# A change to a kernel

A Trainium2 kernel in raw Bass. Each change is traced through the code before it is run; then its result is given, and at the end why.

## The inputs

From the reference program:

~~~python
D_MODEL = 1024
BATCH = 1
SEQ = 256
DEPTH = 2
MIX_WIDTH = D_MODEL
RWKV_WIDTH = MIX_WIDTH // 2
HEAD_SIZE = 64
RWKV_HEADS = RWKV_WIDTH // HEAD_SIZE
DECAY_LORA = 64
AAA_LORA = 64
MV_LORA = 32
GATE_LORA = 128
RWKV_COLS = 3 * RWKV_WIDTH + DECAY_LORA + AAA_LORA + GATE_LORA
POOL_WIDTH = MIX_WIDTH - RWKV_WIDTH
POOL_WINDOWS = (2, 4, 8, 16)
POOL_GROUP = POOL_WIDTH // len(POOL_WINDOWS)
IN_COLS = RWKV_COLS + POOL_WIDTH
GN_EPS = 64e-5
NORM_EPS = 1e-6
N_KEYS = 128
N_EXPERTS = N_KEYS * N_KEYS
PEER_HEADS = 8
PEER_QDIM = 256
PEER_HALF = PEER_QDIM // 2
PEER_TOPK = 16
TOK_BLOCK = 128
N_A_LAYERS = DEPTH // 2
N_B_LAYERS = DEPTH - N_A_LAYERS
D_RNN = D_MODEL
LRU_HEADS = 4
LRU_BLOCK = D_RNN // LRU_HEADS
CONV_WIDTH = 4
LRU_C = 8.0
MLA_HEADS = 16
QK_NOPE = 64
QK_ROPE = 32
V_HEAD = 64
Q_LORA = 384
KV_LORA = 256
ROPE_THETA = 10000.0
Q_BLOCK = 128
ATTN_SCALE = 1.0 / math.sqrt(QK_NOPE + QK_ROPE)
N_EXPERTS_2 = N_KEYS * N_KEYS
PEER_HALF_2 = PEER_QDIM // 2
def setup_inputs(seed=0):
    out = dict(first_inputs(seed))
    for name, value in second_inputs(seed + 1).items():
        if name != "x":
            out[name + "_2"] = value
    return out
def setup_inputs(seed=0):
    import zlib
    import numpy as np
    out = dict(_drawn_inputs(seed))
    spreads = {}
    factors = {'ln1_g': 4.77,
     'w_up': 5.05,
     'a0': 3.014,
     'a_up': 3.254,
     'vres_down': 5.455,
     'vres_mu': 6.845,
     'vres_v0': 5.183,
     'vres_up': 5.301,
     'k_k': 43.416,
     'k_a': 4.692,
     'r_k': 3.383,
     'lnx_g': 23.485,
     'lnx_b': 21.514,
     'pool_scale': 5.471,
     'ln2_g': 3.833,
     'lnf_g': 3.636,
     'norm_mix_g_2': 2.712,
     'norm_ffn_g_2': 3.09,
     'lru_ba_2': 8.0,
     'lru_bx_2': 5.598,
     'kv_ada_b_2': 5.929,
     'kv_norm_g_2': 8.0,
     'mla_kv_latent_g_2': 7.328,
     'mla_q_latent_g_2': 8.0,
     'final_g_2': 7.761}
    for name, (base, spread) in spreads.items():
        noise = np.random.default_rng([zlib.crc32(name.encode()), seed]).standard_normal(out[name].shape)
        drawn = base * np.exp(spread * noise) if base else spread * noise
        out[name] = __import__('jax').numpy.asarray(drawn.astype(out[name].dtype))
    for name, factor in factors.items():
        out[name] = (out[name] * factor).astype(out[name].dtype)
    return out
~~~

## The kernel

This version passes the check below. Parts that the changes do not touch are left out, as marked.

~~~python
from contextlib import ExitStack, contextmanager
import numpy as np
import concourse.bass as bass
from concourse import mybir
F32 = mybir.dt.float32
F32R = mybir.dt.float32r
U32 = mybir.dt.uint32
I32 = mybir.dt.int32
ALU = mybir.AluOpType
ACT = mybir.ActivationFunctionType
AX = mybir.AxisListType
P = 128
T = 256
D = 1024
DC = D // P
TT = T // P
# ... lines 17 to 22 left out
KEYS = 128
EXPERTS = KEYS * KEYS
GN_EPS = 64e-5
EPS = 1e-6
# ... lines 27 to 58 left out
SEGS = {}
# ... lines 60 to 66 left out
        mix = [[("in0", 18), ("out0", 8)], [("in1", 19), ("out1", 8)],
               [("lin", 16), ("lout", 8)],
               [("dkv", 4), ("dq", 3), ("wo", 8)]][l]
# ... lines 70 to 72 left out
        for name, count in mix + [(f"q{l}", 16)]:
# ... lines 74 to 84 left out
TAKEN = {}
_e = 0
for _name in SEGS:
    TAKEN[_name] = _e
    if _name[0] != "v":
        _e += SEGS[_name][1]
TURNED = [6, 12, 18, 26]
FOLD_ORDER = [[], [0, 1, 2, 3, 4, 5], [0, 1, 2, 3, 4, 5], [6, 7, 0, 1, 2, 3, 4, 5]]
# ... lines 93 to 97 left out
AT_TAIL, IN_NORM = 2, [0, 3, 3, 4]
# ... lines 99 to 114 left out
NTH = {p: n for n, p in enumerate(PRODUCTS)}
# ... lines 116 to 122 left out
def tiles_in_loops(eng, first, count, body):
    k = 0
    while k < count and first + k < RAW:
        body(first + k, first + k, k, None)
        k += 1
    turns = (count - k) // 4
    if turns >= 2:
        with eng.Fori(0, turns) as i:
            for j in range(4):
                body(first + k + j + i * 4, first + k + j, k + j + i * 4, i)
        k += 4 * turns
    while k < count:
        body(first + k, first + k, k, None)
        k += 1
class Seen:
    def __init__(self, eng, chain):
        self.eng, self.chain_sem, self.base, self.here = eng, chain, {}, None
    def __call__(self, sem, k=1):
# ... lines 141 to 148 left out
    def skip(self, sem, k):
        if self.here is None:
            self.base[sem.name] = self.base.get(sem.name, 0) + k
        else:
            self.here[2][sem.name] = self.here[2].get(sem.name, 0) + k
    def link(self, ins, sem=None):
        sem = sem or self.chain_sem
        ins.then_inc(sem, 1)
        self(sem)
# ... lines 158 to 168 left out
def build(nc, x_in_dram, w_tiles, u_tiles, v_tiles, params, consts, lora, lru_w, mla_w, mla_uv, keys_t, pool_inv,
          positions, out):
    with ExitStack() as ctx:
        def sb(name, shape, dt=F32):
            return ctx.enter_context(nc.sbuf_tensor(name, shape, dt))
        def sem(name):
            return ctx.enter_context(nc.semaphore(name))
# ... lines 176 to 184 left out
        mods = sb("mods", [P, 48])
        mod_kv = sb("mod_kv", [P, 16])
        gain = sb("gain", [P, DC])
        c_act = sb("c_act", [P, 2, DC])
        acc = sb("acc", [P, D])
        v_first = sb("v_first", [P, G4, T])
# ... lines 191 to 196 stand in the diff
            return par[:, a:a + n]
        def carve(spec):
# ... lines 199 to 221 left out
        rk = carve([("A", quad), ("B", quad), ("zp", (4, T + 16)), ("rw", (15, T)), ("late", (3, D)), ("dec", quad),
                    ("d1", quad), ("Pinv", quad), ("Pprev", quad), ("kk", quad), ("kp", quad), ("tmp", quad),
                    ("Pc", quad), ("a", quad), ("gate", quad), ("K", quad), ("R", quad), ("bonus", quad), ("y", quad),
                    ("lora", (20, P)), ("masks", (NCONST, CH)), ("pa", (4, T + 16)), ("pb", (4, T + 16)),
                    ("inv", quad), ("omu", (16,)), ("hn", (3, 2 * HEADS))])
        wide = carve([("w", (DC, T))])["w"]
# ... lines 228 to 243 left out
        ml = carve([("w", (DC, T)), ("ck", (2, T)), ("krz", (2, T)), ("cq", (3, T)), ("uq", (48, P)),
                    ("uk", (16, P)), ("uv", (2, D)), ("late", (4, D)), ("kn", (DC, T)), ("kr", (T,)), ("qn", (DC, T)),
                    ("qr", (4, T)), ("cos", (T,)), ("sin", (T,)), ("ang", (T,)), ("v", (TT, D)), ("mbias", (TT, T)),
                    ("s", (2, 2, TT, T)), ("pT", (2, TT, T)), ("posi", (T,)), ("posf", (T,)), ("posq", (TT,)),
                    ("posqi", (TT,)), ("st", (4, 8)), ("sq", (3, T)), ("rinv", (T,))])
# ... lines 249 to 257 left out
        SC_SLOT = TK_SLOT - TT * 16 * P // T
        assert SC_SLOT > STEPS + PAIRS + 2 and TK_SLOT > TT * STEPS + 6
        tk = carve([("w", (DC, T)), ("keys", (16, P)), ("q", (16, T)), ("gap", (SC_SLOT * T - 8192,)),
# ... lines 261 to 268 stand in the diff
        flat_of = lambda a: arena[:, a:a + D]
        dve_bufs = [rk["late"][:, 1, :], rk["late"][:, 2, :], flat_of(at_pa), flat_of(at_pa + 4 * (T + 16))]
        first_accs = [quad_buf("a"), quad_buf("gate"), fold_bufs[1], fold_bufs[0], acc[:, :],
# ... lines 272 to 299 left out
        taken = sem("taken")
        par_in = sem("par_in")
        x_in = sem("x_in")
# ... lines 303 to 310 left out
        row_turned = sem("row_turned")
        mod_ready = sem("mod_ready")
        half_out = sem("half_out")
# ... lines 314 to 319 stand in the diff
        h_up = sem("h_up")
        h_split = sem("h_split")
        arena_free = sem("arena_free")
# ... lines 323 to 411 left out
        def _(sp):
# ... lines 413 to 419 left out
            for name, (first, count, source, s0) in SEGS.items():
                def load(n, j, k, i, name=name, source=source, s0=s0):
# ... lines 422 to 430 left out
                    elif source == "u":
                        src = u_tiles[bass.ds(s0 * KEYS + k, 1)].rearrange("a p n -> p (a n)")
                    else:
                        src = v_tiles[s0, :, bass.ds(k, 1), :].rearrange("p a n -> p (a n)")
# ... lines 435 to 462 left out
            for c in range(DC):
                sp.wait_ge(fin, c + 1)
                sp.dma_start(out[:, c, :], wide[:, c, :]).then_inc(out_done, 16)
            sp.wait_ge(out_done, 16 * DC)
        @block.gpsimd
        def _(pool):
            seen = Seen(pool, chains["pool"])
            def fetch_late(l):
                first, count = ADA[l]
                pool.wait_ge(gated, T // 8 * l)
                for t in range(count):
                    if t >= 2:
                        pool.wait_ge(late_folded, FOLDS_BEFORE[l] + t - 1)
                    tile = 8 * FOLD_ORDER[l][t // 8] + t % 8
# ... lines 477 to 483 stand in the diff
                    for h in (0, CH):
                        pool.dma_start(rk["masks"][h:h + CH], consts[h:h + CH, 0:NCONST, h:h + CH])\
# ... lines 486 to 489 left out
                else:
                    pool.dma_start(ml["posi"].bitcast(I32), positions[0:1, :].broadcast_to([P, T])).then_inc(pos_in, 16)
                    for tt in range(TT):
                        pool.dma_start(ml["posqi"][:, tt:tt + 1].bitcast(I32),
                                       positions[0:1, tt * P:(tt + 1) * P].rearrange("a p -> p a")).then_inc(pos_in, 16)
# ... lines 495 to 497 left out
                pool.wait_ge(h_split, DC * HSPLIT[f"ffn{l}"])
# ... lines 499 to 502 left out
        def _(act):
            seen = Seen(act, chains["act"])
            def upper(n, j, i, name):
                early = (FIRST if name == "in0" else FIRST + 16) // RAW
                turn = (j // RAW + 1 + early) if i is None else i + (j // RAW + 1 + early)
                act.wait_ge(loaded[j % RAW], turn * 16)
                if j >= SPL:
                    act.wait_ge(tile_used, n - SPL + 1)
                act.copy(t_hi[:, j % SPL, :], raw[:, j % RAW, :]).then_inc(hi_done, 1)
            def ahead(name):
# ... lines 513 to 521 stand in the diff
                    upper(n, j, i, name)
                    take_out(k, j % 2).then_inc(taken, 1)
                tiles_in_loops(act, first + 2, count - 2, step)
                for k in (count - 2, count - 1):
                    act.wait_ge(tile_used, first + k + 1)
                    take_out(k, (first + k) % 2).then_inc(taken, 1)
                    if then:
# ... lines 529 to 538 stand in the diff
            def split_upper(ready):
                for c in range(DC):
                    seen(ready)
                    act.copy(h_hi[:, c, :], wide[:, c, :]).then_inc(h_up, 1)
            def rwkv(l):
# ... lines 544 to 548 left out
                def beside(p):
                    if p + s == 1:
                        act.wait_ge(taken, got + 1)
                        act.activation(rw[0:64, 12, :], rw[0:64, 12, :], ACT.Tanh).then_inc(lora_in, 1)
                    if p + s == 2:
                        act.wait_ge(taken, got + 2)
                        act.activation(rw[:, 13, :], rw[:, 13, :], ACT.Sigmoid).then_inc(lora_in, 1)
                    if 1 <= p <= 4:
                        g = p - 1
                        act.wait_ge(taken, got + s + p)
# ... lines 559 to 561 left out
                    if p == 3:
                        seen(lora_mm)
                        for g in range(G4):
                            ins = act.activation(rk["dec"][:, g, :], quarter(2, g), ACT.Sigmoid,
                                                 bias=pcol(f"w0{l}")[:, g:g + 1])
                        ins.then_inc(dec_out, 1)
                    elif p == 4:
                        for g in range(G4):
                            ins = act.activation(rk["a"][:, g, :], quarter(4, g), ACT.Sigmoid,
                                                 bias=pcol(f"a0{l}")[:, g:g + 1])
                        seen.link(ins, a_out)
                    elif p == 5:
                        for g in range(G4):
                            ins = act.activation(rk["kp"][:, g, :], rk["a"][:, g, :], ACT.Identity, bias=gain[:, g:g + 1],
                                                 scale=k_a[:, g:g + 1])
                        ins.then_inc(kp_in, 1)
                    elif p == 6:
                        if l:
                            seen(vres_mm)
                            for g in range(G4):
                                ins = act.activation(rk["R"][:, g, :], quarter(2, g), ACT.Sigmoid,
                                                     bias=pcol("vres_v0")[:, g:g + 1])
# ... lines 584 to 714 left out
            def attention():
# ... lines 716 to 739 left out
                for k in range(3):
# ... lines 741 to 743 left out
                    act.copy(ml["cq"][:, k, :], ps[:, (first + k) % 2, 0:T]).then_inc(taken, 1)
# ... lines 745 to 764 left out
                for j in range(AH // 2):
# ... lines 766 to 769 left out
                    for h in (2 * j, 2 * j + 1):
                        if h + 2 < AH:
                            exps(h + 2)
# ... lines 773 to 789 stand in the diff
                def distances(m):
                    if m >= 2:
# ... lines 792 to 796 left out
                def weights(m):
# ... lines 798 to 800 left out
                    for q in range(4):
                        t = 8 * m + 4 + q
                        ins = act.activation(hot_cols[m % 2][:, 4 + q, :], away[:, m % 2, q, :], ACT.Relu, bias=sel[:, 2, t:t + 1],
                                             scale=minus_w[:, 4 * m + q:4 * m + q + 1])
# ... lines 805 to 814 left out
            def peer(l):
# ... lines 816 to 823 left out
                def gelu(k, i, b):
                    act.activation(act_slot(k, i), by_quads(ps[:, b, 0:T]), ACT.Gelu).then_inc(taken, 1)
# ... lines 826 to 838 left out
                act.wait_ge(sel_ready, TT * (l + 1))
# ... lines 840 to 857 left out
                act.wait_ge(tile_used, first + KEYS)
                for tt in range(TT):
# ... lines 860 to 865 stand in the diff
                if l == 3:
                    modulate_for("kv", "dkv")
                    attention()
                else:
                    modulate_for(f"mix{l}", ("in0", "in1", "lin")[l])
                    if l < 2:
# ... lines 872 to 881 stand in the diff
            seen = Seen(dve, chains["dve"])
            link = seen.link
            tts, ts, stt, cp = dve.tensor_tensor, dve.tensor_scalar, dve.scalar_tensor_tensor, dve.tensor_copy
            def lower(n, j, name):
                dve.wait_ge(hi_done, n + 1)
                tts(t_lo[:, j % SPL, :], raw[:, j % RAW, :], t_hi[:, j % SPL, :].bitcast(F32),
                    ALU.subtract).then_inc(lo_done, 1)
            def ahead(name):
                first = SEGS[name][0]
                lower(first, first, name)
                lower(first + 1, first + 1, name)
            def lowers(name):
                first, count = SEGS[name][:2]
# ... lines 895 to 901 stand in the diff
                for k in range(2, count):
                    lower(first + k, first + k, name)
                    take_out(k - 2, (first + k) % 2).then_inc(taken, 1)
# ... lines 905 to 916 stand in the diff
                link(add_bias(l, groups, bank), mod_ready)
            def fold_first(a, b):
                for k in range(a, b):
                    dve.wait_ge(loaded[k % RAW], 16 * (k // RAW + 1))
                    g, kc = divmod(k, 8)
                    into, c = first_accs[g], c_act[:, 0, kc:kc + 1]
                    if kc == 0:
                        link(ts(into, raw[:, k % RAW, :], c, None, ALU.mult), folded)
# ... lines 925 to 938 stand in the diff
                ahead("in0")
                modulated(mods[:, 0:8])
# ... lines 941 to 961 left out
            def fold_late(l, g, kc, i):
# ... lines 963 to 968 left out
                else:
                    ins = stt(into, buf, c, into, ALU.mult, ALU.add)
# ... lines 971 to 1013 stand in the diff
                    tts(h_lo[:, c, :], wide[:, c, :], h_hi[:, c, :].bitcast(F32), ALU.subtract).then_inc(h_split, 1)
            def rwkv(l):
# ... lines 1016 to 1022 left out
                flat = lambda b, h: b[:, 2 * h:2 * h + 2, :].rearrange("p g t -> p (g t)")
# ... lines 1024 to 1035 stand in the diff
                def reach(g):
                    return stt(tmp[:, g, :], r[:, g, :], pcol(f"r_k{l}")[:, g:g + 1], kp[:, g, :], ALU.mult, ALU.mult)
                def beside(p):
# ... lines 1039 to 1044 left out
                    elif p == 6:
                        seen(kp_in)
                        dve.wait_ge(taken, TAKEN[name] + s + 4)
                        link(tts(kp, kp, k_in, ALU.mult))
                    elif p == 7:
                        dve.wait_ge(taken, TAKEN[name] + s + 6)
                        reach(0)
                        reach(1)
                    elif p == 8:
                        dve.wait_ge(taken, TAKEN[name] + s + 8)
                        reach(2)
                        reach(3).then_inc(bonus_in, 1)
                    elif p == 9:
# ... lines 1058 to 1060 left out
                        cp(spread(rk["y"]), hn[:, 2, :].unsqueeze(2).broadcast_to([P, 2 * HEADS, CH])).then_inc(kk_inv, 1)
# ... lines 1062 to 1072 left out
                    elif p == 14:
                        tts(rk["B"], rk["B"], Pinv, ALU.mult)
                        if l:
                            seen(vres_out)
                            dve.wait_ge(taken, TAKEN[name] + s + 12)
# ... lines 1078 to 1082 left out
                        link(tts(rk["R"], r, Pc, ALU.mult))
                for k in range(count):
# ... lines 1085 to 1090 stand in the diff
                        stt(rw[:, m, 1:], ps[:, n % 2, 0:T - 1], mu[:, m:m + 1], rw[:, m, 1:], ALU.mult, ALU.add)\
                            .then_inc(taken, 1)
# ... lines 1093 to 1095 left out
                dve.wait_ge(taken, TAKEN[name] + count)
                if l == 0:
                    dve.wait_ge(row_turned, 4)
# ... lines 1099 to 1200 left out
                if l == 0:
                    dve.wait_ge(row_turned, 6)
# ... lines 1203 to 1205 left out
                for g in range(G4):
                    tts(wide[:, g, :], y[:, g, :], rk["gate"][:, g, :], ALU.mult).then_inc(mix_ready, 1)
                for c in range(G4):
                    seen(h_up)
                    tts(h_lo[:, c, :], wide[:, c, :], h_hi[:, c, :].bitcast(F32), ALU.subtract).then_inc(h_split, 1)
# ... lines 1211 to 1214 left out
            def lru():
# ... lines 1216 to 1219 left out
                def conv(c):
                    dve.wait_ge(taken, got + c + 1)
# ... lines 1222 to 1227 left out
                def one_less(half):
# ... lines 1229 to 1231 left out
                    stt(tau[:, some, :], lr["sq"][:, some, :], 1.0, tau[:, some, :], ALU.add, ALU.mult).then_inc(beta_in, 1)
# ... lines 1233 to 1236 left out
                    link(tts(ig[:, some, :], ig[:, some, :], xc[:, some, :], ALU.mult))
                def recur(c):
# ... lines 1239 to 1246 stand in the diff
                link(ts(sp[:, 2, :], pcol("lam"), -1.0, 0.0, ALU.mult, ALU.max))
                seen(sp_b)
                link(tts(sp[:, 2, :], sp[:, 2, :], sp[:, 1, :], ALU.add))
                ts(sp[:, 3, :], sp[:, 2, :], -8.0, None, ALU.mult)
                ts(sp[:, 4, :], sp[:, 2, :], 8.0, None, ALU.mult).then_inc(sp_c, 1)
                for k in range(count):
# ... lines 1253 to 1258 stand in the diff
                        inputs(0)
                    elif k == 9:
# ... lines 1261 to 1270 left out
                for c in range(DC):
                    seen(gelu_out)
                    tts(wide[:, c, :], lr["gate"][:, c, :], lr["hs"][:, c, :], ALU.mult).then_inc(mix_ready, 1)
                modulation(2, [3, 4, 5], 4, 6)
                split_lower()
            def attention():
# ... lines 1277 to 1281 left out
                def angle(dst, quarter, add):
# ... lines 1283 to 1287 left out
                    link(stt(dst, tmp[:, 1, :], -float(C3), dst, ALU.mult, ALU.add))
                    if add:
# ... lines 1290 to 1298 stand in the diff
                    link(dve.reciprocal(ml["rinv"], ml["rinv"]))
                    for c in range(n):
# ... lines 1301 to 1314 left out
                dve.wait_ge(taken, TAKEN["dkv"] + 4)
# ... lines 1316 to 1321 left out
                dve.wait_ge(taken, TAKEN["dq"] + 3)
# ... lines 1323 to 1484 left out
            def experts_out(l):
                name = f"v{l}"
                first = SEGS[name][0]
                g2 = mods[:, 40:48]
# ... lines 1489 to 1520 left out
                dve.wait_ge(tile_used, first + KEYS)
                for tt in range(TT):
# ... lines 1523 to 1568 stand in the diff
            mm = pe.matmul
            def products(name, a=0, b=None, fresh=False):
                first, count = SEGS[name][:2]
                def step(n, j, k, i, fresh=False):
                    pe.wait_ge(lo_done, n + 1)
                    if not (TAKEN[name] == 0 and i is None and k < 2):
                        pe.wait_ge(taken, k + (TAKEN[name] - 1))
                    o = ps[:, j % 2, 0:T]
                    hi = t_hi[:, j % SPL, :].rearrange("p (c m) -> p c m", c=DC)
                    lo = t_lo[:, j % SPL, :].rearrange("p (c m) -> p c m", c=DC)
                    for c in range(DC):
                        if fresh:
                            seen(h_split)
                        mm(o, hi[:, c, :], h_hi[:, c, :], start=(c == 0), stop=False)
                        mm(o, hi[:, c, :], h_lo[:, c, :], start=False, stop=False)
                        ins = mm(o, lo[:, c, :], h_hi[:, c, :], start=False, stop=(c == DC - 1))
                    ins.then_inc(tile_used, 1)
                if fresh and TAKEN[name] == 0:
                    step(first, first, 0, None, True)
                    step(first + 1, first + 1, 1, None)
                    a = 2
                elif fresh:
                    step(first, first, 0, None, True)
                    a = 1
                in_loops(pe, name, a, b or count, step)
            def column_sums(src, bank, g):
                for m in range(8):
                    ins = mm(ps[:, bank, 8 * g + m:8 * g + m + 1], src[:, m * P:(m + 1) * P], ones[:, 0:1],
                             start=True, stop=True)
                ins.then_inc(row_turned, 1)
# ... lines 1599 to 1613 stand in the diff
                             start=True, stop=True)
                return ins
# ... lines 1616 to 1622 left out
            def by_head(src, bank):
                wide_of = src.rearrange("p g t -> p (g t)").rearrange("p (a c) -> p a c", c=P)
                for g in range(G4):
                    for tt in range(TT):
                        ins = mm(ps[:, bank + g // 2, (g % 2) * T + tt * P:(g % 2) * T + (tt + 1) * P],
                                 wide_of[:, tt * G4 + g, :], ident, start=True, stop=True)
# ... lines 1629 to 1638 stand in the diff
                for m in range(4):
                    ins = mm(ps[:, 6 + m // 2, (m % 2) * T:(m % 2 + 1) * T], lw[:, 8 + m, :], rw[:, 13, :],
# ... lines 1641 to 1669 left out
                pe.wait_ge(taken, TAKEN[name] + SEGS[name][1])
# ... lines 1671 to 1679 left out
                def of_chunk(name, k, j, terms):
                    bank = pair_bank(NTH[name, k] % 8)
# ... lines 1682 to 1783 left out
                for g in range(G4):
                    src = rk["pa"] if g % 2 == 0 else rk["pb"]
                    ins = mm(ps[:, POOL_BANKS[g], 0:T], lw[:, 16 + g, :], src[:, g, 16:], start=True, stop=True)
                ins.then_inc(pool_mm, 1)
            def lru():
                def head_gates(h):
# ... lines 1790 to 1792 left out
                    for gate in range(2):
                        for jt in range(2):
                            for ic in range(2):
                                ins = mm(ps[:, LRU_BANKS[h] + gate, jt * T:(jt + 1) * T],
# ... lines 1797 to 1805 stand in the diff
                products("lin", 6, 8)
                head_gates(2)
# ... lines 1808 to 1812 left out
            def attention():
# ... lines 1814 to 1855 left out
                def attend(j):
                    pe.wait_ge(pt_out, 2 * j + 2)
                    if j:
                        pe.wait_ge(h_split, DC * HSPLIT["wo"] + j)
                    for kt in range(TT):
                        for h in (2 * j, 2 * j + 1):
                            a = 64 * (h % 2)
# ... lines 1863 to 1881 stand in the diff
                values_up(3, 6, 3)
                seen(cq_ready)
# ... lines 1884 to 1900 left out
            def peer(l):
                products(f"q{l}", fresh=True)
                pe.wait_ge(keys_in, 16 * (l + 1))
                pe.wait_ge(taken, TAKEN[f"q{l}"] + 16)
# ... lines 1905 to 1924 left out
                def gate(b):
# ... lines 1926 to 1933 left out
                pe.wait_ge(taken, TAKEN[f"u{l}"] + KEYS)
# ... lines 1935 to 1941 left out
                def step(n, j, k, i):
# ... lines 1943 to 1945 left out
                    one, last = (i is None and k == 0), (i is None and k == KEYS - 1)
# ... lines 1947 to 1956 left out
                step(first, first, 0, None)
# ... lines 1958 to 1971 stand in the diff
                                               sum_sb[:, tt, (2 * m + c) * P:(2 * m + c + 1) * P], ident)
                    ins.then_inc(moe_t, 1)
# ... lines 1974 to 1997 stand in the diff
def _tiles(w, pad=0):
    w = np.asarray(w)
# ... lines 2000 to 2042 left out
    for n, src in (("conv_b", "lru_conv_b_2"), ("ba", "lru_ba_2"), ("bx", "lru_bx_2"), ("lam", "lru_lambda_2")):
# ... lines 2044 to 2099 left out
    return {"x_in": xt, "w_tiles": w, "u_tiles": u, "v_tiles": v, "params": par, "consts": _constants(),
            "lora": lora, "lru_w": lru, "mla_w": mla, "mla_uv": uv, "keys_t": keys, "pool_inv": inv,
            "positions": np.asarray(i["positions_2"])}
# ... lines 2103 to 2113 left out
~~~

## The check

Each version is built for the chip and then run in the instruction-level simulator with its race detector on. The run must end, and the outputs must be finite and agree with the reference within bounds. A version can fail by a data race, a semaphore race, a deadlock, NaN or inf, wrong values, a read of memory that it has not written, or a refusal by the build. The simulator fills memory that was never written with NaN and refuses most reads of bytes that still belong to an earlier tile.

## Change 1, to the kernel above

~~~diff
--- before.py
+++ after.py
@@ -191,6 +191,8 @@
         sel = sb("sel", [P, 3, T])
         minus_w = sb("minus_w", [P, T // 2])
         ps = ctx.enter_context(nc.psum_tensor("ps", [P, 8, 512], F32))
+        row_sums = ps[:, 2:5:2, 0:1].rearrange("p t one -> p (t one)")
+        rinv_all = ps[:, 2, 0:T]
         ident, ones, head_ones, iota = (cst[:, k, :] for k in range(4))
         def pcol(name):
             a, n = PCOLS[name]
@@ -261,8 +263,9 @@
                     ("sc", (TT, 16, P)), *choice])
         sum_sb = carve([("gap", (24 * D,)), ("sum", (TT, D))])["sum"]
         oh1 = sb("oh1", [P, 2, 4, P])
-        ms_all = oh1[:, 0, 0:2, :].rearrange("p a k -> p (a k)")
-        rinv_all = oh1[:, 0, 2:4, :].rearrange("p a k -> p (a k)")
+        by_row = sb("by_row", [P, 2 * TT])
+        eps = sb("eps", [P, 1])
+        root_of_row, rinv_of_row = by_row[:, 0:TT], by_row[:, TT:2 * TT]
         oh2 = sb("oh2", [P, 2, 4, P])
         fold_bufs = [v[:, :, :, :].rearrange("p a q k -> p (a q k)") for v in (oh1, oh2)]
         quad_buf = lambda n: rk[n].rearrange("p g t -> p (g t)")
@@ -314,6 +317,12 @@
         chains = {e: sem(f"chain_{e}") for e in ("act", "dve", "pool")}
         squares = sem("squares")
         sumsq = sem("sumsq")
+        x_new = sem("x_new")
+        eps_in = sem("eps_in")
+        rinv_rows = sem("rinv_rows")
+        rinv_wide = sem("rinv_wide")
+        lat_squares = sem("lat_squares")
+        lat_sums = sem("lat_sums")
         ms_ready = sem("ms_ready")
         root = sem("root")
         normed = sem("normed")
@@ -477,7 +486,10 @@
                     pool.dma_start(fold_bufs[t % 2], w_tiles[first + tile]).then_inc(ada_in[t % 2], 16)
             for l in range(4):
                 if l:
-                    seen(arena_free, DC if l == 2 else 1)
+                    if l == 2:
+                        pool.wait_ge(arena_free, DC)
+                    else:
+                        pool.wait_ge(x_new, DC * l)
                     pool.wait_ge(row_turned, TURNED[l - 1] + IN_NORM[l])
                 if l < 2:
                     pool.dma_start(rk["lora"], lora[l]).then_inc(small_in, 16)
@@ -513,9 +525,17 @@
                 first = SEGS[name][0]
                 upper(first, first, None, name)
                 upper(first + 1, first + 1, None, name)
-            def uppers(name):
+            def uppers_and_squares(name, then):
                 first, count = SEGS[name][:2]
-                tiles_in_loops(act, first + 2, count - 2, lambda n, j, k, i: upper(n, j, i, name))
+                for k in range(2, count):
+                    upper(first + k, first + k, None, name)
+                    if k >= 3:
+                        act.wait_ge(taken, TAKEN[name] + k - 2)
+                        square_of(k - 3)
+                upper(first + count, first + count, None, then)
+                for c in range(count - 3, count):
+                    act.wait_ge(taken, TAKEN[name] + c + 1)
+                    square_of(c)
             def project(name, take_out, then=None):
                 first, count = SEGS[name][:2]
                 def step(n, j, k, i):
@@ -529,10 +549,18 @@
                         upper(first + k + 2, first + k + 2, None, then)
             def at(k):
                 return bass.ds(k, 1) if not isinstance(k, int) else slice(k, k + 1)
+            def square_of(c):
+                act.activation(wide[:, c, :], x[:, c, :], ACT.Square).then_inc(squares, 1)
+            def squares_from(ready, base):
+                for c in range(DC):
+                    act.wait_ge(ready, base + c + 1)
+                    square_of(c)
             def norm():
-                seen(ms_ready)
-                act.activation(rinv_all, ms_all, ACT.Sqrt).then_inc(root, 1)
-            def modulate(shift):
+                seen(sumsq)
+                act.activation(root_of_row, row_sums, ACT.Sqrt, scale=1.0 / D, bias=eps[:, 0:1]).then_inc(root, 1)
+            def modulate(shift, mods_done=0):
+                if mods_done:
+                    act.wait_ge(mod_ready, mods_done)
                 for c in range(DC):
                     seen(normed)
                     act.activation(h_hi[:, c, :], wide[:, c, :], ACT.Identity, bias=shift[:, c:c + 1]).then_inc(h_up, 1)
@@ -773,17 +801,32 @@
                         turned(h)
                 attended(AH // 2 - 1)
             def modulate_for(which, then):
-                if which != "mix0":
+                first = SEGS[then][0]
+                if which == "mix0":
+                    act.wait_ge(x_in, 16)
+                    for c in range(DC):
+                        square_of(c)
+                    norm()
                     ahead(then)
-                if which != "mix3":
+                    modulate(mods[:, 0:8])
+                elif which == "mix3":
+                    ahead(then)
+                    modulate(mods[:, 0:8])
+                elif which.startswith("ffn"):
                     norm()
-                if which == "mix0":
+                    upper(first + 1, first + 1, None, then)
+                    modulate(mods[:, 24:32])
+                else:
                     ahead(then)
-                if which == "kv":
-                    modulate(mod_kv[:, 0:8])
-                else:
-                    a = 0 if which.startswith("mix") else 24
-                    modulate(mods[:, a:a + 8])
+                    if which == "mix2":
+                        squares_from(arena_free, 0)
+                    else:
+                        squares_from(x_new, DC * (0 if which == "mix1" else 2))
+                    norm()
+                    if which == "kv":
+                        modulate(mod_kv[:, 0:8], 10)
+                    else:
+                        modulate(mods[:, 0:8], 2 if which == "mix1" else 0)
             def odd_hots(l, last_two):
                 away = acc[:, :].rearrange("p (b q k) -> p b q k", b=2, q=4)
                 n = T // 8
@@ -860,6 +903,7 @@
                     ins = act.copy(sum_sb[:, tt, 512:1024], ps[:, 3 + 2 * tt, :])
                 ins.then_inc(half_out, 1)
             act.wait_ge(par_in, 32)
+            act.wait_ge(eps_in, 1)
             act.activation(c_act[:, 0, :], pcol("c0"), ACT.Silu).then_inc(c_ready, 1)
             act.activation(c_act[:, 1, :], pcol("c1"), ACT.Silu).then_inc(c_ready, 1)
             for l in range(4):
@@ -872,10 +916,11 @@
                         rwkv(l)
                     else:
                         lru()
-                uppers(("out0", "out1", "lout", "wo")[l])
+                uppers_and_squares(("out0", "out1", "lout", "wo")[l], f"q{l}")
                 modulate_for(f"ffn{l}", f"q{l}")
                 peer(l)
                 if l % 2:
+                    squares_from(x_new, DC * l)
                     norm()
         @block.vector
         def _(dve):
@@ -895,7 +940,7 @@
                 tiles_in_loops(dve, first + 2, count - 2, lambda n, j, k, i: lower(n, j, name))
             def at(k):
                 return bass.ds(k, 1) if not isinstance(k, int) else slice(k, k + 1)
-            def add_products(name, gate):
+            def add_products(name, gate, then):
                 first, count = SEGS[name][:2]
                 def take_out(k, b):
                     return stt(x[:, k, :], ps[:, b, 0:T], gate[:, k:k + 1], x[:, k, :], ALU.mult, ALU.add)
@@ -905,12 +950,14 @@
                 for k in (count - 2, count - 1):
                     dve.wait_ge(tile_used, first + k + 1)
                     take_out(k, (first + k) % 2).then_inc(taken, 1)
+                    if k == count - 2:
+                        lower(first + count, first + count, then)
                 dve.wait_ge(taken, TAKEN[name] + count)
             def add_bias(l, groups, bank):
                 bias = pcol(f"ada_b{l}")
                 a, b = 8 * groups[0], 8 * groups[-1] + 8
-                if a == 48:
-                    return tts(mod_kv[:, :], ps[:, bank, a:b], pcol("kv_ada_b"), ALU.add)
+                if a >= 48:
+                    return tts(mod_kv[:, a - 48:b - 48], ps[:, bank, a:b], pcol("kv_ada_b")[:, a - 48:b - 48], ALU.add)
                 return tts(mods[:, a:b], ps[:, bank, a:b], bias[:, a:b], ALU.add)
             def modulation(l, groups, bank, turned):
                 dve.wait_ge(row_turned, TURNED[l - 1] + turned)
@@ -925,14 +972,11 @@
                     else:
                         link(stt(into, raw[:, k % RAW, :], c, into, ALU.mult, ALU.add), folded)
             def first_norm():
-                dve.wait_ge(x_in, 16)
-                square()
                 dve.wait_ge(c_ready, 2)
-                fold_first(0, 4)
-                mean_square()
-                fold_first(4, 7)
+                fold_first(0, 7)
                 inverse_root()
                 fold_first(7, FIRST)
+                seen(rinv_wide)
                 dve.wait_ge(row_turned, 2)
                 link(tts(mods[:, 0:16], ps[:, 5, 0:16], pcol("ada_b0")[:, 0:16], ALU.add))
                 link(stt(gain[:, :], mods[:, 8:16], 1.0, pcol("mix_g0"), ALU.add, ALU.mult))
@@ -971,43 +1015,39 @@
                 ins.then_inc(late_folded, 1)
                 done = g * 8 + kc + 1 if i is None else i * 8 + (g * 8 + kc + 1)
                 dve.wait_ge(late_folded, done + FOLDS_BEFORE[l])
-            def statistics(then=None):
-                square()
-                if then:
-                    ahead(then)
-                mean_square()
-                inverse_root()
-            def square():
-                for c in range(0, DC, 2):
-                    tts(wide[:, c:c + 2, :], x[:, c:c + 2, :], x[:, c:c + 2, :], ALU.mult).then_inc(squares, 1)
-            def mean_square():
-                seen(sumsq)
-                ts(ms_all, ps[:, 2, 0:T], 1.0 / D, EPS, ALU.mult, ALU.add).then_inc(ms_ready, 1)
             def inverse_root():
                 seen(root)
-                link(dve.reciprocal(rinv_all, rinv_all))
+                dve.reciprocal(rinv_of_row, root_of_row).then_inc(rinv_rows, 1)
             def scaled_by(to, g, c, done):
                 stt(to[:, c, :], x[:, c, :], g[:, c:c + 1], rinv_all, ALU.mult, ALU.mult).then_inc(done, 1)
-            def modulated(shift):
+            def modulated(shift, late=None):
                 def lower_of(c):
                     seen(h_up)
                     stt(h_lo[:, c, :], wide[:, c, :], shift[:, c:c + 1], h_hi[:, c, :].bitcast(F32), ALU.add, ALU.subtract)\
                         .then_inc(h_split, 1)
+                before = 4 if late else 2
                 for c in range(DC):
+                    if late and c == before:
+                        late()
                     scaled_by(wide, gain, c, normed)
-                    if c >= 2:
-                        lower_of(c - 2)
-                lower_of(DC - 2)
-                lower_of(DC - 1)
-            def norm(g, scale, shift, then):
+                    if c >= before:
+                        lower_of(c - before)
+                for c in range(DC - before, DC):
+                    lower_of(c)
+            def norm(g, scale, shift, then, begun=False, late=None):
+                first = SEGS[then][0]
                 if then == "dq":
                     ahead(then)
-                else:
-                    statistics(then)
-                if then == "dq":
                     modulation(3, [0, 1], 5, IN_NORM[3])
+                elif not begun:
+                    lower(first, first, then)
                 link(stt(gain[:, :], scale, 1.0, g, ALU.add, ALU.mult))
-                modulated(shift)
+                if then != "dq":
+                    inverse_root()
+                    seen(rinv_wide)
+                modulated(shift, late)
+                if then != "dq":
+                    lower(first + 1, first + 1, then)
             def split_lower():
                 for c in range(DC):
                     seen(h_up)
@@ -1024,12 +1064,8 @@
                 halves = lambda b: b.rearrange("p (b g) t -> p b (g t)", b=2)
                 spread = lambda b: b.rearrange("p g t -> p (g t)").rearrange("p (a h) -> p a h", h=CH)
                 mu = pcol(f"mu{l}")
-                if l:
-                    dve.wait_ge(row_turned, TURNED[0] + IN_NORM[1])
-                    modulation(1, [2], 3, IN_NORM[1])
                 ts(rk["omu"][:, 0:15], mu, -1.0, 1.0, ALU.mult, ALU.add)
                 ts(gain[:, 0:4], pcol(f"k_a{l}"), -1.0, 1.0, ALU.mult, ALU.add).then_inc(omu_ready, 1)
-                dve.memset(rk["zp"][:, :, 0:16], 0.0)
                 link(dve.memset(keep, 1.0))
                 dve.memset(starts(keep), 0.0)
                 link(dve.memset(rk["Pprev"].rearrange("p g (c t) -> p (g c) t", t=CH)[:, :, 0:1], 1.0))
@@ -1085,6 +1121,10 @@
                     n, m = first + k, IN_ORDER[l][k]
                     if k + 2 < count:
                         lower(n + 2, n + 2, name)
+                    if k == 1:
+                        if l:
+                            modulation(1, [2], 3, IN_NORM[1])
+                        dve.memset(rk["zp"][:, :, 0:16], 0.0)
                     if not 14 <= m < 18:
                         m = min(m, 14)
                         seen(zm_done)
@@ -1239,8 +1279,6 @@
                     seen(beta)
                     link(tts(ig[:, c, :], ig[:, c, :], tau[:, c, :], ALU.mult))
                     link(dve.tensor_tensor_scan(lr["hs"][:, c, :], lr["a"][:, c, :], ig[:, c, :], 0.0, ALU.mult, ALU.add))
-                dve.wait_ge(row_turned, TURNED[1] + IN_NORM[2])
-                modulation(2, [2], 3, IN_NORM[2])
                 dve.memset(rp[:, :, 0:3], 0.0)
                 link(ts(sp[:, 0, :], pcol("lam"), -1.0, None, ALU.mult))
                 tts(sp[:, 0, :], sp[:, 0, :], pcol("lam"), ALU.max).then_inc(sp_a, 1)
@@ -1253,6 +1291,8 @@
                     n = first + k
                     if k + 2 < count:
                         lower(n + 2, n + 2, "lin")
+                    if k == 1:
+                        modulation(2, [2], 3, IN_NORM[2])
                     if k < 8:
                         conv(k)
                     elif k == 8:
@@ -1290,9 +1330,9 @@
                         link(ts(dst, dst, add, None, ALU.add))
                     link(ts(dst, dst, 3.1415925, -3.1415925, ALU.min, ALU.max), ang_ready)
                 def squares_of(lat, n):
-                    tts(ml["sq"][:, 0:n, :], ml[lat], ml[lat], ALU.mult).then_inc(squares, 1)
+                    tts(ml["sq"][:, 0:n, :], ml[lat], ml[lat], ALU.mult).then_inc(lat_squares, 1)
                 def mean_of(n):
-                    seen(sumsq)
+                    seen(lat_sums)
                     ts(ml["rinv"], ps[:, 2, 0:T], 1.0 / (n * P), EPS, ALU.mult, ALU.add).then_inc(ms_ready, 1)
                 def normed_lat(lat, n, g, done):
                     seen(root)
@@ -1523,46 +1563,49 @@
                     ins = cp(sum_sb[:, tt, 0:512], ps[:, 2 + 2 * tt, :])
                 ins.then_inc(moe_out, 1)
                 if l < 3:
-                    modulation(l + 1, FOLD_ORDER[l + 1][:AT_TAIL], 1, AT_TAIL)
+                    modulation(l + 1, FOLD_ORDER[l + 1][1:2], 1, 1)
                 for m in range(4):
                     seen(moe_t)
                     for c in range(2):
-                        ins = stt(x[:, 2 * m + c, :], ps[:, [6, 7, 0, 1][m], c * T:(c + 1) * T], g2[:, 2 * m + c:2 * m + c + 1],
-                                  x[:, 2 * m + c, :], ALU.mult, ALU.add)
-                if l in (1, 3):
-                    link(ins)
-                return ins
+                        stt(x[:, 2 * m + c, :], ps[:, [6, 7, 0, 1][m], c * T:(c + 1) * T], g2[:, 2 * m + c:2 * m + c + 1],
+                                  x[:, 2 * m + c, :], ALU.mult, ALU.add).then_inc(x_new, 1)
+            def last_turned(l):
+                return lambda: modulation(l, FOLD_ORDER[l][0:1], 1, 2)
+            dve.memset(eps[:, :], EPS).then_inc(eps_in, 1)
             dve.wait_ge(par_in, 32)
             for l in range(4):
                 if l == 3:
-                    norm(pcol("kv_g"), mod_kv[:, 8:16], mod_kv[:, 0:8], "dkv")
+                    norm(pcol("kv_g"), mod_kv[:, 8:16], mod_kv[:, 0:8], "dkv", late=last_turned(3))
                     attention()
                 else:
                     if l == 0:
                         first_norm()
+                    elif l == 1:
+                        norm(pcol("mix_g1"), mods[:, 8:16], mods[:, 0:8], "in1", late=last_turned(1))
                     else:
-                        norm(pcol(f"mix_g{l}"), mods[:, 8:16], mods[:, 0:8], ("in0", "in1", "lin")[l])
+                        modulation(2, FOLD_ORDER[2][0:1], 1, 2)
+                        norm(pcol("mix_g2"), mods[:, 8:16], mods[:, 0:8], "lin")
                     if l < 2:
                         rwkv(l)
                     else:
                         lru()
-                add_products(("out0", "out1", "lout", "wo")[l], mods[:, 16:24])
-                norm(pcol(f"ffn_g{l}"), mods[:, 32:40], mods[:, 24:32], f"q{l}")
+                add_products(("out0", "out1", "lout", "wo")[l], mods[:, 16:24], f"q{l}")
+                norm(pcol(f"ffn_g{l}"), mods[:, 32:40], mods[:, 24:32], f"q{l}", begun=True)
                 lowers(f"q{l}")
                 choose(l)
                 gates(l)
-                ins = experts_out(l)
+                experts_out(l)
                 if l == 1:
-                    statistics()
+                    inverse_root()
+                    seen(rinv_wide)
                     for c in range(DC):
                         scaled_by(x, pcol("lnf_g"), c, arena_free)
                     seen(arena_free, DC)
                 elif l == 3:
-                    statistics()
+                    inverse_root()
+                    seen(rinv_wide)
                     for c in range(DC):
                         scaled_by(wide, pcol("final_g"), c, fin)
-                else:
-                    link(ins, arena_free)
         @block.tensor
         def _(pe):
             seen = Seen(pe, None)
@@ -1599,15 +1642,31 @@
             def late_sums(l, a, b, bank):
                 for turn in range(a, b):
                     column_sums(late_acc(l, turn), bank, FOLD_ORDER[l][turn])
-            def sum_squares(src, n):
+            def row_squares(c):
+                seen(squares)
+                for tt in range(TT):
+                    ins = mm(ps[:, 2 + 2 * tt, 0:1], wide[:, c, tt * P:(tt + 1) * P], ones[:, 0:1], start=(c == 0),
+                             stop=(c == DC - 1))
+                if c == DC - 1:
+                    ins.then_inc(sumsq, 1)
+            def spread_rows():
+                seen(rinv_rows)
+                for tt in range(TT):
+                    ins = mm(ps[:, 2, tt * P:(tt + 1) * P], rinv_of_row[:, tt:tt + 1].broadcast_to([P, P]), ident,
+                             start=True, stop=True)
+                ins.then_inc(rinv_wide, 1)
+            def products_and_squares(name):
+                products(name, 0, 4, fresh=True)
+                for k in range(4, DC):
+                    products(name, k, k + 1)
+                    row_squares(k - 4)
+                for c in range(4, DC):
+                    row_squares(c)
+            def latent_squares(n):
+                seen(lat_squares)
                 for c in range(n):
-                    if n != DC:
-                        if c == 0:
-                            seen(squares)
-                    elif c % 2 == 0:
-                        seen(squares)
-                    ins = mm(ps[:, 2, 0:T], ones, src[:, c, :], start=(c == 0), stop=(c == n - 1))
-                ins.then_inc(sumsq, 1)
+                    ins = mm(ps[:, 2, 0:T], ones, ml["sq"][:, c, :], start=(c == 0), stop=(c == n - 1))
+                ins.then_inc(lat_sums, 1)
             def head_sum(src, bank):
                 for b in range(2):
                     ins = mm(ps[:, bank + b, :], head_ones, src[:, 2 * b:2 * b + 2, :].rearrange("p g t -> p (g t)"),
@@ -1629,10 +1688,15 @@
                 return ins
             def rwkv(l):
                 rw, lw, name, s = rk["rw"], rk["lora"], f"in{l}", 2 + l
-                products(name, 0, s + 2, fresh=True)
+                if l:
+                    products(name, 0, 1, fresh=True)
+                    late_sums(1, AT_TAIL, IN_NORM[1], 3)
+                    products(name, 1, s + 2)
+                else:
+                    products(name, 0, s + 2, fresh=True)
                 pe.wait_ge(small_in, SMALL[f"mix{l}"])
                 if l:
-                    pe.wait_ge(mod_ready, 2)
+                    pe.wait_ge(mod_ready, 3)
                 seen(lora_in, 2)
                 for m in range(8):
                     mm(ps[:, 2 + m // 2, (m % 2) * T:(m % 2 + 1) * T], lw[:, m, :], rw[:, 12, :], start=True, stop=True)
@@ -1797,9 +1861,11 @@
                                          lr["wts"][:, ((gate * 4 + h) * 2 + ic) * 2 + jt, :], lr["xc"][:, 2 * h + ic, :],
                                          start=(ic == 0), stop=(ic == 1))
                     ins.then_inc(gates_mm, 1)
-                products("lin", 0, 4, fresh=True)
+                products("lin", 0, 1, fresh=True)
+                late_sums(2, AT_TAIL, IN_NORM[2], 3)
+                products("lin", 1, 4)
                 pe.wait_ge(small_in, SMALL["mix2"])
-                pe.wait_ge(mod_ready, 5)
+                pe.wait_ge(mod_ready, 7)
                 head_gates(0)
                 products("lin", 4, 6)
                 head_gates(1)
@@ -1863,19 +1929,21 @@
                             ins = mm(ps[a:a + 64, 6, 0:T], ml["v"][:, kt, 64 * h:64 * h + 64], ml["pT"][:, h % 2, kt, :],
                                      start=(kt == 0), stop=(kt == 1))
                     ins.then_inc(av_mm, 1)
-                products("dkv", fresh=True)
+                products("dkv", 0, 1, fresh=True)
+                late_sums(3, AT_TAIL, IN_NORM[3], 5)
+                products("dkv", 1)
                 late_sums(3, 4, 6, 3)
                 products("dq", 0, 1, fresh=True)
-                sum_squares(ml["sq"], 2)
+                latent_squares(2)
                 products("dq", 1)
                 pe.wait_ge(small_in, SMALL["mix3"])
                 seen(ck_ready)
                 keys_up(0, 4)
                 keys_up(1, 5)
-                sum_squares(ml["sq"], 3)
+                latent_squares(3)
                 keys_up(2, 6)
                 keys_up(3, 7)
-                pe.wait_ge(mod_ready, 9)
+                pe.wait_ge(mod_ready, 12)
                 values_up(0, 3, 0)
                 values_up(1, 4, 1)
                 values_up(2, 5, 2)
@@ -1958,14 +2026,14 @@
                 tiles_in_loops(pe, first + 1, KEYS - 1, lambda n, j, k, i: step(n, j, k + 1, i))
                 if l < 3:
                     pe.wait_ge(late_folded, FOLDS_BEFORE[l + 2])
-                    late_sums(l + 1, 0, AT_TAIL, 1)
+                    late_sums(l + 1, 1, 2, 1)
                 for m in range(4):
                     if m == 0:
                         seen(moe_out)
                     elif m == 2:
                         seen(half_out)
                     elif m == 3 and l < 3:
-                        pe.wait_ge(mod_ready, (1, 4, 7)[l])
+                        pe.wait_ge(mod_ready, (1, 5, 9)[l])
                     for c in range(2):
                         for tt in range(TT):
                             ins = pe.transpose(ps[:, [6, 7, 0, 1][m], c * T + tt * P:c * T + (tt + 1) * P],
@@ -1974,24 +2042,30 @@
             pe.wait_ge(par_in, 32)
             seen(c_ready, 2)
             for l in range(4):
-                sum_squares(wide, DC)
+                for c in range(DC):
+                    row_squares(c)
+                spread_rows()
                 if l == 0:
                     for g in range(2):
                         pe.wait_ge(folded, 8 * g + 8)
                         column_sums(first_accs[g], 5, g)
-                else:
-                    late_sums(l, AT_TAIL, IN_NORM[l], 5 if l == 3 else 3)
+                elif l != 2:
+                    late_sums(l, 0, 1, 1)
                 if l < 2:
                     rwkv(l)
                 elif l == 2:
                     lru()
                 else:
                     attention()
-                products(("out0", "out1", "lout", "wo")[l], fresh=True)
-                sum_squares(wide, DC)
+                products_and_squares(("out0", "out1", "lout", "wo")[l])
+                spread_rows()
                 peer(l)
                 if l % 2:
-                    sum_squares(wide, DC)
+                    for c in range(DC):
+                        row_squares(c)
+                    spread_rows()
+                    if l == 1:
+                        late_sums(2, 0, 1, 1)
 def _by_chunk(a, n):
     a = np.asarray(a)
     return np.moveaxis(a.reshape(*a.shape[:-1], n, P), -1, 0)
~~~

### Trace

1. Hunks in order.
- `row_sums` = column 0 of PSUM banks 2 and 4; `rinv_all` moves from `oh1` to bank 2, columns 0:256.
- New SBUF `by_row` (16 bytes) and `eps` (4 bytes); six new semaphores.
- Pool's prefetch waits `x_new` or `arena_free`.
- Act: `uppers_and_squares`, `square_of`, `squares_from`; `norm` takes the root of `row_sums`; `modulate_for` is reordered.
- DVE: `add_products` lowers one tile of `then`; `statistics` goes; `modulated` gets a lag of 4 and `late`; the rwkv and lru modulations move to k == 1, and the `zp` memset moves there too.
- Latents get `lat_squares` and `lat_sums`.
- The tail turns one group; `x_new` counts each x column.
- PE: `row_squares`, `spread_rows`, `products_and_squares`, moved `late_sums`, new `mod_ready` constants.

2. Operands. `scaled_by` has x in SBUF and `rinv_all` in PSUM, so one PSUM tensor input, which the Trainium skill's PSUM page allows. `row_squares` writes one fp32 column per bank. Its start at c = 0 clears bits only in banks 2 and 4, while the interleaved products use banks 0 and 1. In `spread_rows` the stationary operand is one column broadcast to 128 and the moving one is `ident`, giving out[m, n] = rinv[n] on every partition: the right spread. `eps` is written before `eps_in`, which Act waits for.

3. Values. The sum over partitions of wide[:, c, tokens] lands per token on partition t of bank 2 + 2*tt. Root with scale 1/D and bias EPS, then reciprocal, gives the old quantity.

4. Output projection: can Act, DVE and PE block one another? Act at k = 3 does upper 3, then waits for `take_out(0)`. DVE does lower 2, then `take_out(0)`, needing only upper 2. PE does products 0 to 3, product 4, then row_squares(0). In a middle trip, k = 5, Act waits for take_out(2), which needs lower 4 and hence upper 4, already issued. At the end, Act issues the upper of tile first + 8 before the last three squares. DVE lowers it between take_out(6) and take_out(7). No cycle appears in the printed order.

5. Does square_of(0) overwrite `wide` while the old split reads it? Act waits `taken` +1. That take-out follows a product whose fresh step waited for all eight `h_split`, and the lower split is the last reader. Ordered.

6. Counts of `mod_ready`. Layer 1: tail 1, late 2, group 2 makes 3, remainder 4. Next tail 5, late 6, group 2 makes 7, remainder 8, tail 9, late 10, groups 0 and 1 make 11, groups 2 and 3 make 12. The waits 1, 3, 5, 7, 9, 10 and 12 match. Act's wait of 2 for mix1 matches the late one. In `modulated`, the late shift arrives at c = 4, before the first `lower_of`, so the shift is in place.

7. Bank 1 reuse: `late_sums(l, 0, 1, 1)` follows eight `row_squares` fed by eight `x_new`, so the x updates that read bank 1 are finished. The later product into bank 1 waits for `h_split`, which DVE raises after reading the late group. Ordered.

8. The moved `late_sums(1, AT_TAIL, IN_NORM[1], 3)` reads accumulators after product 0, while DVE writes `omu`, `keep` and `Pprev` without the removed wait. The mapping of the late accumulators stands in left-out lines, so this stays open.

9. Who still reads bank 2 when `row_squares` starts again? In an ordinary norm, the DVE `scaled_by` calls each lead to `normed`, `h_up`, `h_split`. The next bank 2 writer on PE is behind the fresh products, which wait for all eight. After an ffn norm the same holds through q products. Closed for those paths.

10. The end of l = 1 is different. DVE runs `scaled_by(x, pcol("lnf_g"), c, arena_free)` for c = 0..7. Each trip reads all 256 columns of `rinv_all`, that is `ps[:, 2, 0:T]`, and raises `arena_free` by one. Act has gone on to `modulate_for("mix2", ...)`: `ahead("lin")`, then `squares_from(arena_free, 0)`. Its first trip waits only for `arena_free` 1, squares x column 0 and raises `squares`.

11. PE after the l = 1 `spread_rows` does `late_sums(2, 0, 1, 1)` in bank 1, then enters l = 2 with `row_squares(0)`. The only wait is `seen(squares)`, met by that first square. It then writes `ps[:, 2, 0:1]` with start=True, and `ps[:, 4, 0:1]`. What orders this write with scaled_by 1 to 7, which still read bank 2? `squares` 1 implies `arena_free` 1, which implies only scaled_by 0. The DVE wait `seen(arena_free, DC)` holds DVE alone. `late_sums` is printed and contains only `column_sums`, with no wait. Nothing closes it.

12. Concrete timing: after scaled_by 0, Act squares 256 elements in a fraction of a microsecond while DVE has seven more instructions of similar length. Act's two uppers need no DVE norm result, so they can run during the rinv chain. Row c = 0 then enters bank 2 while scaled_by 2 or so reads it. For partition p, column 0 of `rinv_all` is token 0's factor and becomes a sum of squares. The Trainium skill's PSUM page says a TensorE write beside a VectorE read in one bank and quadrant is a collision, whatever the columns. Here column 0 overlaps as well.

13. At l = 3's end the last `scaled_by(wide, ...)` has no later PE writer, so that side closes. At l = 0 and l = 2 the squares wait for `x_new` and no reader of `rinv_all` is pending.

14. Weighing: no deadlock, illegal operand or unwritten read emerges from the printed lines. The open matter of step 8 would be a data race too. The certain fault is in steps 10 to 12: the old `rinv_all` lay in SBUF, and its move to bank 2 together with column-wise squares from `arena_free` lets PE overwrite it under DVE. Wrong values would follow, but the race detector should meet the unordered pair first. The forecast is a data race on PSUM bank 2.

Verdict before the run: it fails with a data race (chance of passing: 5 in 100).

### Result

The version failed with a data race.

~~~text
PsumBankConflict: PSUM bank conflict (core 0): PE WRITE(ps) and the earlier DVE READ(ps) both use PSUM bank 2, partitions 0-31, and nothing orders them: the earlier instruction is DVE instruction #2333 and engine PE is only synchronized with DVE instructions through #2326.
Prior Instruction I-10487 : DVE TensorScalarPtr out=[dt.float32@x_set+1792:[[2048, 128], [1, 256]]] in=[dt.float32@x_set+1792:[[2048, 128], [1, 256]], dt.float32@par_set+377:[[481, 128], [1, 1]], dt.float32@ps_set+1024:[[4096, 128], [1, 256]]] op0=AluOpType.mult reverse0=False op1=AluOpType.mult reverse1=False apply_transpose=False is_tensor_scalar_addr=False is_scalar_tensor_tensor=True is_tensor_tensor_scan=False negate_second_output=False  update:S[arena_free]++1
Current Instruction I-20124 :  PE Matmult wait:S[squares]>=41 out=[dt.float32@ps_set+1024:[[4096, 128], [1, 1]]] in=[dt.float32@cst_set+128:[[512, 128], [1, 1]], dt.float32@arena_set:[[32768, 128], [1, 128]]] start_tensor_calc=True stop_tensor_calc=False tile_size=(128, 128) tile_position=(0, 0) 
~~~

## Trying a fix

Steps 10 to 12 found this. The DVE read #2333, out at `x_set+1792`, is `scaled_by` for c = 7; PE is synchronized only through #2326, c = 0. The PE wait `squares` 41 is five passes of eight plus `square_of(0)` of mix2. PE must await all eight `arena_free` increments.

~~~diff
--- before.py
+++ after.py
@@ -2067,4 +2067,5 @@
                     if l == 1:
                         late_sums(2, 0, 1, 1)
+                        pe.wait_ge(arena_free, DC)
 def _by_chunk(a, n):
     a = np.asarray(a)
~~~

Each `scaled_by` of the lnf norm raises `arena_free` once, so a count of `DC` puts all eight bank 2 reads before the next `row_squares(0)`. Those instructions need only `rinv_wide`, which PE has already raised, so no cycle arises. No printed line raises the semaphore beyond `DC`. The remaining risk is a second fault in layers 2 and 3, which this run had not completed: moved late sums or DVE writes that lost their `row_turned` wait, partly in left-out lines. Chance of passing: 72 in 100.

The patched version passed the check.

The run confirms that the eight-count wait is enough for the simulator's check; the patched version was not run on a chip. It cures the fault, since no bank 2 write of mix2 can precede the last `rinv_all` read. It gives up the overlap of PE's first row sums with the remaining `scaled_by` trips. Act's squares may still overlap them, and `late_sums(2, 0, 1, 1)` stays before the wait. The forecast's second fault in layers 2 and 3, partly a matter of left-out lines, did not show.

## Why change 1 failed

The deciding rule is in the message: two engines use one PSUM bank and quadrant and nothing orders them; the Trainium skill's page "PSUM — Partial Sum Buffer" gives the error on a chip: two engines in one bank and quadrant at once collide. In the kernel before the change `rinv_all` lay in `oh1` (SBUF), and DVE itself made the squares after its scaling. A chip is exposed to that error and to an overwritten column 0 (not run).

The trace in hindsight. Steps 10 to 12 decided it, and they hold. The waits of step 6, recounted as 1, 3, 5, 7, 9, 10 and 12, agree with the code. "while scaled_by 2 or so reads it" in step 12 was a timing guess, which the message neither confirms nor needs. Step 8 rested on left-out accumulator lines. The patched version keeps that moved `late_sums`, so the simulator finds no race there; the chip was not run. The DVE loop in `add_products` that step 4 walks is printed, partly in the kernel and partly in the diff, and the patched version keeps that order too.

To carry over. When an operand moves from SBUF into a PSUM bank and later work starts on its readers' column-by-column signals, check that the next TensorE write to that bank and quadrant is ordered after the last reader, not just after the first signal.
